# A change to a kernel

A Trainium2 kernel in raw Bass. Each change is traced through the code before it is run; then its result is given, and at the end why.

## The inputs

From the reference program:

~~~python
D_MODEL = 2048
BATCH = 1
SEQ = 256
DEPTH = 2
CHUNK = 64
N_EVEN = (DEPTH + 1) // 2
N_ODD = DEPTH // 2
POOL_WIDTH = D_MODEL // 2
POOL_WINDOWS = (2, 4, 8, 16)
POOL_GROUP = POOL_WIDTH // len(POOL_WINDOWS)
GLA_HEADS = 4
GLA_DV = (D_MODEL // 2) // GLA_HEADS
GLA_DK = GLA_DV // 2
GLA_GATE_RANK = 16
GLA_TAU = 16.0
OFF_Q = POOL_WIDTH
OFF_K = OFF_Q + GLA_HEADS * GLA_DK
OFF_V = OFF_K + GLA_HEADS * GLA_DK
OFF_R = OFF_V + GLA_HEADS * GLA_DV
OFF_LR = OFF_R + GLA_HEADS * GLA_DV
P_AB = OFF_LR + GLA_GATE_RANK
MIX_AB = POOL_WIDTH + GLA_HEADS * GLA_DV
ATT_HEADS = 16
ATT_HEAD_DIM = D_MODEL // ATT_HEADS
ATT_PAST_CHUNKS = 8
REL_CLIP = 256
FFN_DIM = 5504
CONV_WIDTH = 3
ALPHA = (2.0 * DEPTH) ** 0.25
BETA = (8.0 * DEPTH) ** -0.25
LN_EPS = 1e-5
kernel_name = "hybrid_pool_gla_chunkattn_deepnorm_adaln"
_drawn_inputs = setup_inputs
def setup_inputs(seed: int = 0) -> dict:
    key = jax.random.key(seed)
    ks = jax.random.split(key, 20)
    D = D_MODEL
    def nrm(k, shape, scale):
        return jax.random.normal(k, shape, jnp.float32) * scale
    return {
        "x": nrm(ks[0], (BATCH, SEQ, D), 1.0),
        "c": nrm(ks[1], (BATCH, D), 1.0),
        "w_ada": nrm(ks[2], (DEPTH, D, 6 * D), 0.2 * D ** -0.5),
        "b_ada": nrm(ks[3], (DEPTH, 6 * D), 0.01),
        "ln_g": 1.0 + nrm(ks[4], (DEPTH, 2, D), 0.02),
        "ln_b": nrm(ks[5], (DEPTH, 2, D), 0.02),
        "w_in_ab": nrm(ks[6], (N_EVEN, D, P_AB), D ** -0.5),
        "w_gate_lr": nrm(ks[7], (N_EVEN, GLA_GATE_RANK, GLA_HEADS * GLA_DK), GLA_GATE_RANK ** -0.5),
        "b_gate": nrm(ks[8], (N_EVEN, GLA_HEADS * GLA_DK), 0.1),
        "gla_norm_g": 1.0 + nrm(ks[9], (N_EVEN, GLA_HEADS * GLA_DV), 0.02),
        "w_pool": nrm(ks[10], (N_EVEN, len(POOL_WINDOWS), POOL_GROUP, POOL_GROUP), POOL_GROUP ** -0.5),
        "pool_scale": 1.0 + nrm(ks[11], (N_EVEN, POOL_WIDTH), 0.02),
        "w_out_ab": nrm(ks[12], (N_EVEN, MIX_AB, D), BETA * MIX_AB ** -0.5),
        "w_qkv": nrm(ks[13], (N_ODD, D, 3 * D), D ** -0.5),
        "rel_bias": nrm(ks[14], (N_ODD, ATT_HEADS, 2 * REL_CLIP + 1), 0.5),
        "w_o": nrm(ks[15], (N_ODD, D, D), BETA * D ** -0.5),
        "w_up": nrm(ks[16], (DEPTH, D, 2 * FFN_DIM), D ** -0.5),
        "conv_w": nrm(ks[17], (DEPTH, CONV_WIDTH, FFN_DIM), CONV_WIDTH ** -0.5),
        "conv_b": nrm(ks[18], (DEPTH, FFN_DIM), 0.02),
        "w_down": nrm(ks[19], (DEPTH, FFN_DIM, D), BETA * FFN_DIM ** -0.5),
    }
def setup_inputs(seed=0):
    import zlib
    import numpy as np
    out = dict(_drawn_inputs(seed))
    spreads = {}
    factors = {'b_ada': 5.477,
     'w_gate_lr': 3.425,
     'b_gate': 8.0,
     'gla_norm_g': 8.0,
     'pool_scale': 8.0,
     'conv_b': 8.0}
    for name, (base, spread) in spreads.items():
        noise = np.random.default_rng([zlib.crc32(name.encode()), seed]).standard_normal(out[name].shape)
        drawn = base * np.exp(spread * noise) if base else spread * noise
        out[name] = __import__('jax').numpy.asarray(drawn.astype(out[name].dtype))
    for name, factor in factors.items():
        out[name] = (out[name] * factor).astype(out[name].dtype)
    return out
~~~

## The kernel

This version passes the check below. Parts that the changes do not touch are left out, as marked.

~~~python
import concourse.bass as bass
from concourse import mybir
from contextlib import ExitStack
D = 2048
S = 256
P = 128
F = 5504
KT = D // P
NT = S // P
NCOL = 512
UNIT = 2048
CH = 64
POOL_W = D // 2
WINDOWS = (2, 4, 8, 16)
PG = POOL_W // len(WINDOWS)
GH, GDV, GDK, GRANK, GTAU = 4, 256, 128, 16, 16.0
OFF_Q = POOL_W
OFF_K = OFF_Q + GH * GDK
OFF_V = OFF_K + GH * GDK
OFF_R = OFF_V + GH * GDV
OFF_LR = OFF_R + GH * GDV
AH, AD = 16, 128
REL = 256
DEPTH = 2
ALPHA = (2.0 * DEPTH) ** 0.25
EPS = 1e-5
FT = F // P
# ... lines 28 to 31 left out
ADA_HALVES = KT // 2
CONST_COLS = 7 * P
BAND = 3 * P
def plan():
    four = (4, 4, 4, 4)
# ... lines 37 to 43 stand in the diff
        phases += [(layer, "up_a", FT_A // 2, four, 4),
                   (layer, "down_a", 4, (4, 4, 4, 4, 2, 2), 0 if last else 2),
                   (layer, "up_b", FT_B // 2 + 1, four, 0 if last else 5),
                   (layer, "down_b", 4, (4, 4, 4, 4, 4, 3), 0 if last else 2)]
    out, unit, chunk, block = {}, 0, 0, 8
    for layer, name, chunks, kts, blocks in phases:
# ... lines 50 to 55 left out
def build(nc, A, out):
# ... lines 57 to 60 left out
    PH = plan()
    ctx = ExitStack()
    with ctx:
# ... lines 64 to 74 left out
        ada_acc = place("ada_acc", [P, NCOL], region(NCOL * 4))
        gate = place("gate", [P, D], region(D * 4))
        r_u = region(2 * KT * S * 4)
        uhi = place("u_hi", [P, KT, S], r_u, f32r)
        ulo = place("u_lo", [P, KT, S], r_u + KT * S * 4, f32r)
# ... lines 80 to 86 left out
        mod = place("mod", [P, DEPTH * 96], region(DEPTH * 96 * 4))
# ... lines 88 to 113 left out
        w_lrh = place("w_lr_hi", [P, KT, GRANK], r_w + 40960 + 1024, f32r)
        w_lrl = place("w_lr_lo", [P, KT, GRANK], r_w + 40960 + 2048, f32r)
        lr = place("lr", [P, NT, GRANK], r_u + KT * S * 4 + 8 * S * 4 + 4096)
        lrT = place("lr_T", [GRANK, S], r_u + KT * S * 4 + 8 * S * 4 + 4096 + 128)
        w_g = place("w_gate", [GRANK, GH * GDK], r_s + 8192)
        acc_start = place("ada_acc_start", [P, NCOL], r_w + 40960)
# ... lines 120 to 126 stand in the diff
        prob = place("prob", [P, 2, 3 * P], r_s + 4096)
        probT = place("prob_T", [P, 2, 3 * P], r_s + 7168)
        def cst(i):
# ... lines 130 to 138 left out
        gbn = small[:, 64:112].rearrange("p (h s) -> p h s", h=8)
# ... lines 140 to 145 left out
        bank = [ctx.enter_context(nc.psum_tensor(f"bank{i}", [P, NCOL], f32)) for i in range(8)]
        T = bank[4:6]
        ada_p = bank[6]
        sems = {}
        def sem(name):
            if name not in sems:
                sems[name] = ctx.enter_context(nc.semaphore(name))
            return sems[name]
# ... lines 154 to 157 left out
        w_used = sem("w_used")
        acc_free = sem("acc_free")
# ... lines 160 to 162 left out
        a_out = sem("ada_out")
# ... lines 164 to 166 left out
        u32_done = sem("u32_done")
        u_hi_done = sem("u_hi_done")
        u_ready = sem("u_ready")
        U_FIRST, U_MIX, U_LN, U_ATT = 0, 8, {0: 16, 1: 24, 2: 48}, 32
        T_X, T_MIX, T_LN = 0, 8, {0: 16, 1: 24, 2: 32}
# ... lines 172 to 180 left out
        y_sum = sem("y_sum")
        y_done = sem("y_done")
        H0 = {"up_a": 0, "up_b": FT_A // 2}
# ... lines 184 to 196 stand in the diff
        block = ctx.enter_context(nc.Block())
        def pairs(e, lo, hi, body):
            n = (hi - lo) // 2
            assert 2 * n == hi - lo
# ... lines 201 to 203 left out
            elif n:
                with e.Fori(0, n) as i:
                    body(lo, i)
                    body(lo + 1, i)
        def ada_of(key, lo, c0, i):
            src = ADA.get((*key, lo))
            if src is None:
# ... lines 211 to 217 stand in the diff
        def unit_no(ph, c0, i, j):
            u = ph["unit"] + c0 * ph["n"] + j
            return u, u + 2 * ph["n"] * i
        def ada_rows(e, ns, acc, m, lo, hi):
            for r in range(lo, hi):
                half = r // 2
                if r % 2 == 0:
                    e.wait_ge(a_loaded[half % ADA_SLOTS], 32 * m + 16 * (half // ADA_SLOTS + 1))
                w = ada_w[:, half % ADA_SLOTS, r % 2, :]
                if r == 0:
                    ns.tensor_scalar(acc[:, :], w, silu_c[:, 0:1], None, ALU.mult).then_inc(a_step, 1)
                else:
                    e.wait_ge(a_step, m * KT + (A0 + r))
                    ns.scalar_tensor_tensor(acc[:, :], w, silu_c[:, r:r + 1], acc[:, :],
                                            ALU.mult, ALU.add).then_inc(a_step, 1)
        @block.sync
        def _(sp):
            def load_unit(ph, c0, i, j, halves):
                u, un = unit_no(ph, c0, i, j)
                sp.wait_ge(w_lo, un + 1)
                for dst, src in halves(raw[:, u % RAW_SLOTS, :]):
                    sp.dma_start(dst, src).then_inc(w_loaded[u % RAW_SLOTS], 16)
            def load_half(blk, half):
                layer, part, n, m = blk
                sp.wait_ge(a_step, m * KT + 2 * half + 2)
                w = A["w_ada"][layer].rearrange("(k p) (s n c) -> p k s n c", p=P, s=6, n=4)
                sp.dma_start(ada_w[:, half % ADA_SLOTS], w[:, 2 * half:2 * half + 2, part, n, :]
                             ).then_inc(a_loaded[half % ADA_SLOTS], 16)
            def phase(key, lo, hi, mix=False):
# ... lines 247 to 261 left out
                def body(c0, i):
                    beside, c = ada_of(key, lo, c0, i), 2 * i + c0
                    for j in range(ph["n"]):
                        k = ph["kts"][j]
                        if name in ("up_a", "up_b"):
                            load_unit(ph, c0, i, j, lambda r: [
                                (r.rearrange("p (k s f) -> p k s f", k=k, s=2)[:, :, s, :],
                                 w[:, 4 * j:4 * j + 4, s, c, :]) for s in range(2)])
                        else:
                            k0, cut = base + first[j], (k + 1) // 2
                            load_unit(ph, c0, i, j, lambda r: [
                                (r[:, a * NCOL:b * NCOL].rearrange("p (k n) -> p k n", n=NCOL),
                                 w[:, k0 + a:k0 + b, c, :]) for a, b in ((0, cut), (cut, k))])
                        if mix and j == 1 and c0 == lo and i == 0:
                            for blk in [GLA_FIRST] * (layer == 0) + [
                                    (*b, MIX_FIRST[layer] + n) for n, b in enumerate(MIX[layer])]:
                                for half in range(ADA_HALVES):
                                    load_half(blk, half)
                        if beside and j:
                            blk, row, n_rows = beside
                            so_far = after[ph["n"], n_rows // 2]
                            for half in range(so_far[j - 1], so_far[j]):
                                load_half(blk, row // 2 + half)
# ... lines 285 to 291 left out
            def gate_load(layer, part, uses):
                if uses:
                    sp.wait_ge(y_done, uses)
                sp.dma_start(gate[:, :], A["b_ada"][layer:layer + 1, part * D:(part + 1) * D].broadcast_to((P, D))
                             ).then_inc(sem("gate_in"), 16)
            def ln_load(s):
                layer, which = divmod(s, 2)
                if s:
                    sp.wait_ge(sem("ln_done"), s)
# ... lines 301 to 320 left out
            sp.dma_start(consts[:, :], A["consts"]).then_inc(sem("const_in"), 16)
            for half in range(ADA_HALVES):
                load_half((0, 0, 0, 0), half)
            row_list = [A["b_ada"][l] for l in range(DEPTH)]
            for l in range(DEPTH):
                row_list += [A["conv_w"][l, i] for i in range(3)] + [A["conv_b"][l]]
            row_list += [A["pool_scale"][0], A["gla_norm_g"][0]]
            for i, src in enumerate(row_list):
# ... lines 329 to 344 stand in the diff
            sp.dma_start(b_g[:, :], A["b_gate"][0:1, :].broadcast_to((P, GH * GDK))).then_inc(sem("gla_in"), 16)
            sp.dma_start(band[:, :, :], A["band"]).then_inc(sem("pool_in"), 16)
            for g in range(4):
                sp.dma_start(w_pool[:, g], A["w_pool"][0, g].rearrange("(k p) n -> p k n", p=P)
# ... lines 349 to 355 left out
            sp.wait_ge(sem("ln_done"), 2)
# ... lines 357 to 363 left out
            sp.wait_ge(sem("att_s"), AH)
# ... lines 365 to 368 left out
            for n in range(4):
                sp.wait_ge(sem("ln_chunk"), 13 + n)
                sp.dma_start(out_v[:, :, n * NCOL:(n + 1) * NCOL], x[:, :, n * NCOL:(n + 1) * NCOL]
                             ).then_inc(sem("out_done"), 16)
            sp.wait_ge(sem("out_done"), 4 * 16)
        @block.scalar
        def _(act):
            def hi_unit(ph, c0, i, j, width):
                u, un = unit_no(ph, c0, i, j)
                act.wait_ge(w_loaded[u % RAW_SLOTS], 32 * (u // RAW_SLOTS + 1) + 16 * ph["n"] * i)
                if u >= HL_SLOTS:
                    act.wait_ge(wh_used, un - 1)
                    act.wait_ge(w_lo, un + (RAW_SLOTS - 1))
                nc.scalar.activation(whi[:, u % HL_SLOTS, 0:width], raw[:, u % RAW_SLOTS, 0:width], ACT.Copy
                                     ).then_inc(w_hi, 1)
            def steps(key, lo, hi, mid=None, tail=None, more=True):
                ph = PH[key]
                def body(c0, i):
                    own = 2 if key[1] == "up_b" and c0 == 11 else ph["n"]
                    for j in range(2, own + 2):
                        if j >= own and not more and c0 == hi - 1:
                            continue
                        width = ph["kts"][j] * NCOL if j < own else UNIT
                        hi_unit(ph, c0, i, j, width)
                        if j == 2 and mid:
                            mid(c0, i)
                    if tail:
                        tail(c0, i)
                if hi - lo == 1 or not more:
                    for c in range(lo, hi):
                        body(c, 0)
                else:
                    pairs(act, lo, hi, body)
            def chunk_end(key, c0, i):
                ph = PH[key]
                own = 2 if key[1] == "up_b" and c0 == 11 else ph["n"]
                act.wait_ge(w_used, unit_no(ph, c0, i, own)[1])
            def copy_out(dst, key):
                def tail(c0, i):
                    chunk_end(key, c0, i)
                    for t in range(NT):
                        ins = nc.scalar.activation(dst(t, c0, i), bank[2 * (c0 % 2) + t][:, :], ACT.Copy)
                    ins.then_inc(acc_free, 1)
                return tail
            def piece(g, t, src, kt, scale=None, bias=None, src_sbuf=False):
                act.wait_ge(u_ready, g + 1)
                slot = t % 2 if isinstance(t, int) else 0
                for k in range(2):
                    ins = nc.scalar.activation(u32[:, slot, k * S:(k + 1) * S], src(k), ACT.Identity,
                                               scale=scale(k), bias=bias(k) if bias else 0.0)
                ins.then_inc(u32_done, 1)
                act.wait_ge(u32_done, g + 1)
                if not src_sbuf:
                    pass
                nc.scalar.activation(uhi[:, kt:kt + 2, :], u32[:, slot, :].rearrange("p (k s) -> p k s", k=2),
                                     ACT.Copy).then_inc(u_hi_done, 1)
            act.wait_ge(sem("c_T"), 1)
            nc.scalar.activation(silu_c[:, :], bank[2][:, 0:KT], ACT.Silu).then_inc(sem("silu_c"), 1)
            for v in range(8):
                act.wait_ge(t_full, T_X + v + 1)
# ... lines 429 to 453 stand in the diff
            act.wait_ge(acc_free, 2 + 8)
            for t in range(NT):
                nc.scalar.activation(z[:, t, OFF_R:OFF_LR], z[:, t, OFF_R:OFF_LR], ACT.Silu).then_inc(sem("silu_r"), 1)
            def pool_T(g):
                if g >= 2:
                    act.wait_ge(t_full, T_MIX + g - 1)
# ... lines 460 to 462 left out
            def mix_piece(v, col):
                act.wait_ge(t_full, T_MIX + v + 1)
                act.wait_ge(u_ready, U_MIX + v + 1)
# ... lines 466 to 469 left out
                act.wait_ge(t_free, 2 + T_MIX + v + 1)
                nc.scalar.activation(uhi[:, 2 * v:2 * v + 2, :], u32[:, v % 2, :].rearrange("p (k s) -> p k s", k=2),
                                     ACT.Copy).then_inc(u_hi_done, 1)
# ... lines 473 to 483 left out
            nc.scalar.activation(kdec[:, :, :], kdec[:, :, :], ACT.Exp, scale=-1.0).then_inc(sem("ls"), 1)
            act.wait_ge(sem("ls"), 2)
            nc.scalar.activation(kdec[:, :, :], kdec[:, :, :], ACT.Ln, bias=1.0).then_inc(sem("ls"), 1)
            act.wait_ge(sem("qk_T"), 1)
            for j in range(2):
                nc.scalar.activation(qdT[:, 2 * j:2 * j + 2, :], bank[j].rearrange("p (h s) -> p h s", h=2), ACT.Copy,
                                     scale=float(GDK) ** -0.5)
# ... lines 491 to 497 left out
            for j in range(2):
                nc.scalar.activation(bank[j][:, :], bank[2 + j][:, :], ACT.Exp, scale=-1.0).then_inc(sem("exp_b"), 1)
# ... lines 500 to 507 left out
            def ln_and_u(s, shift):
# ... lines 509 to 512 left out
                for v in range(8):
                    act.wait_ge(t_full, T_LN[s] + v + 1)
                    act.wait_ge(u_ready, U_LN[s] + v + 1)
# ... lines 516 to 524 left out
            def hidden(layer, name, c0, i, nf=2):
# ... lines 526 to 529 left out
                for k in range(nf):
                    ins = nc.scalar.activation(gc[:, k, :], T[1][:, k * S:(k + 1) * S], ACT.Identity,
                                               scale=cols[:, bass.ds(col + 2 * FT + k, 1)],
                                               bias=cols[:, bass.ds(col + 3 * FT + k, 1)])
# ... lines 534 to 539 left out
            def mlp(layer):
                for name in ("up_a", "up_b"):
# ... lines 542 to 549 left out
                    for c in range(last, last + 1):
                        if name == "up_b":
# ... lines 552 to 558 left out
                            ins.then_inc(acc_free, 1)
# ... lines 560 to 568 left out
            for s in range(AH + 3):
# ... lines 570 to 584 left out
                if s >= 3:
                    h = s - 3
                    act.wait_ge(sem("att_o"), h + 1)
                    nc.scalar.activation(uhi[:, h, :], bank[2 + h % 2][:, 0:S], ACT.Copy).then_inc(u_hi_done, 1)
# ... lines 589 to 593 left out
        def _(dve):
# ... lines 595 to 599 left out
            def lo_unit(ph, c0, i, j, width):
                u, un = unit_no(ph, c0, i, j)
                dve.wait_ge(w_hi, un + 1)
                if u >= HL_SLOTS:
                    dve.wait_ge(w_used, un - 1)
                nc.vector.tensor_tensor(wlo[:, u % HL_SLOTS, 0:width], raw[:, u % RAW_SLOTS, 0:width],
                                        whi[:, u % HL_SLOTS, 0:width].bitcast(f32), ALU.subtract).then_inc(w_lo, 1)
            def ada_evac(blk):
                layer, part, n, m = blk
                dve.wait_ge(a_sum, m + 1)
                if part in (2, 5):
                    dve.wait_ge(sem("gate_in"), 16 * GATE_NO[layer, part])
                    to = gate[:, bass.ds(n * NCOL, NCOL)]
                    nc.vector.scalar_tensor_tensor(to, ada_p[:, :], 1.0, to, ALU.add, ALU.add).then_inc(a_out, 1)
                else:
                    at = bass.ds(n * 4 + (96 * layer + KT * part), 4)
                    nc.vector.scalar_tensor_tensor(mod[:, at], ada_p[:, 0:4], 1.0 if part in (1, 4) else 0.0,
                                                   cols[:, at], ALU.add, ALU.add).then_inc(a_out, 1)
            mixed = {0: 0, 1: 0}
            def mix_rows(layer, n):
                for r in range(mixed[layer], mixed[layer] + n):
                    k, row = divmod(r, KT)
                    ada_rows(dve, nc.vector, mix_accs[layer][k], MIX_FIRST[layer] + k, row, row + 1)
                mixed[layer] += n
            def ada_evac_mix(layer):
                dve.wait_ge(a_sum, MIX_FIRST[layer] + len(MIX[layer]))
                for part in sorted({b[1] for b in MIX[layer]}):
                    mine = [k for k, b in enumerate(MIX[layer]) if b[1] == part]
                    to = 96 * layer + KT * part + 4 * MIX[layer][mine[0]][2]
# ... lines 629 to 632 left out
                ins.then_inc(a_out, len(MIX[layer]))
            def steps(key, lo, hi, mid=None, tail=None, more=True):
                ph = PH[key]
                split = {(4, 16): (6, 5, 5, 0), (4, 8): (3, 3, 2, 0), (6, 8): (2, 2, 2, 1, 1, 0)}
                def body(c0, i):
                    beside = ada_of(key, lo, c0, i)
                    own = 2 if key[1] == "up_b" and c0 == 11 else ph["n"]
                    for j in range(2, own + 2):
                        if j < own or more or c0 != hi - 1:
                            lo_unit(ph, c0, i, j, ph["kts"][j] * NCOL if j < own else UNIT)
                        if j == 2 and mid:
                            mid(c0, i)
                        if beside:
                            blk, row, n_rows = beside
                            now = split[ph["n"], n_rows]
                            row += sum(now[:j - 2])
                            ada_rows(dve, nc.vector, ada_acc, blk[3], row, row + now[j - 2])
                    if tail:
                        tail(c0, i)
                    if beside and beside[1] + beside[2] == KT:
                        ada_evac(beside[0])
# ... lines 654 to 658 left out
            def u_lo(g, dst_kt, slot):
                dve.wait_ge(u_hi_done, g + 1)
                nc.vector.tensor_tensor(ulo[:, dst_kt, :], u32[:, slot, :].rearrange("p (k s) -> p k s", k=2),
                                        uhi[:, dst_kt, :].bitcast(f32), ALU.subtract).then_inc(u_ready, 1)
            def y_out(key, first, stats):
                ph = PH[key]
                def tail(c0, i):
                    y = Y0[key] + c0 + 2 * i
                    cs = bass.ds(2 * NCOL * i + c0 * NCOL, NCOL)
                    dve.wait_ge(w_used, unit_no(ph, c0, i, ph["n"])[1])
# ... lines 669 to 671 left out
                    ins.then_inc(acc_free, 1)
                    dve.wait_ge(acc_free, ph["chunk"] + c0 + 2 * i + 3)
# ... lines 674 to 683 left out
                    else:
                        nc.vector.tensor_copy(t1[:, 0:1], mod[:, 0:1]).then_inc(y_done, 1)
# ... lines 686 to 693 left out
            def layer_norm(s, last):
# ... lines 695 to 716 left out
                if not last:
# ... lines 718 to 720 left out
                    nc.vector.tensor_copy(t1[:, 0:1], mod[:, 0:1]).then_inc(sem("ln_done"), 1)
# ... lines 722 to 763 left out
            nc.vector.memset(var[:, 0:1], 0.0).then_inc(a_out, 1)
            nc.vector.memset(var[:, 1:2], 0.0).then_inc(u_ready, 2)
            nc.vector.memset(sd[:, 0:1], 0.0).then_inc(t_free, 2)
            nc.vector.memset(sd[:, 1:2], 0.0).then_inc(acc_free, 2)
            nc.vector.memset(rs[:, 0:1], 0.0).then_inc(h_mul, 1)
            def start_acc(b):
                return acc_start if b % 2 else ada_acc
            dve.wait_ge(sem("silu_c"), 1)
            ada_rows(dve, nc.vector, ada_acc, 0, 0, KT)
            dve.wait_ge(sem("rows_T"), 1)
            nc.vector.tensor_copy(cols[:, 0:2 * 96 + 4 * FT], bank[0][:, 0:2 * 96 + 4 * FT]).then_inc(sem("cols_in"), 1)
# ... lines 775 to 795 stand in the diff
                                    ).then_inc(sem("lr_lo"), 1)
            ada_rows(dve, nc.vector, ada_acc, GLA_FIRST[3], 0, KT)
            dve.wait_ge(sem("lr"), 1)
            nc.vector.tensor_copy(lr[:, :, :], bank[7][:, 0:NT * GRANK].rearrange("p (t r) -> p t r", t=NT)
# ... lines 800 to 804 left out
            def mix_lo(v):
                u_lo(U_MIX + v, slice(2 * v, 2 * v + 2), v % 2)
# ... lines 807 to 826 left out
            dve.wait_ge(t_full, T_MIX + 4)
# ... lines 828 to 844 left out
            dve.wait_ge(sem("sc_zero"), 1)
            for t in range(NT):
                for h in range(GH):
# ... lines 848 to 854 stand in the diff
                                            bank[j].rearrange("p (h v) -> p h v", h=2))
            link(ins)
            for c in (1, 2):
                for h in range(GH):
                    to = state[:, 1, h, :] if c == 1 else state3[:, h, :]
                    ins = nc.vector.scalar_tensor_tensor(to, state[:, c - 1, h, :], decay[:, h, c:c + 1],
                                                         bank[2 * c + h // 2][:, (h % 2) * GDV:(h % 2 + 1) * GDV],
                                                         ALU.mult, ALU.add)
# ... lines 863 to 873 stand in the diff
            link(ins)
            nc.vector.tensor_scalar(gvar, gmv[:, :, 1], EPS, None, ALU.add).then_inc(sem("gla_var"), 1)
            dve.wait_ge(sem("gla_var"), 1)
            rstd(gvar, gsd, grs, gt, "gla_var", "gla_sd", 1)
            dve.wait_ge(sem("silu_r"), 2)
# ... lines 879 to 885 stand in the diff
                for t in range(NT):
                    o = z[:, t, OFF_Q + h * GDV:OFF_Q + (h + 1) * GDV]
# ... lines 888 to 896 stand in the diff
            layer_norm(1, False)
            steps((1, "qkv"), 0, 4)
            steps((1, "qkv"), 4, 8)
            steps((1, "qkv"), 8, 12)
            for s in range(1, AH + 3):
# ... lines 902 to 923 left out
                if s >= 3:
                    h = s - 3
                    dve.wait_ge(u_hi_done, U_ATT + h + 1)
                    nc.vector.tensor_tensor(ulo[:, h, :], bank[2 + h % 2][:, 0:S], uhi[:, h, :].bitcast(f32),
                                            ALU.subtract).then_inc(u_ready, 1)
# ... lines 929 to 933 left out
        def _(pe):
            def unit(ph, c0, i, j, parts, u_of, first, last, banks, after=None, late=None):
                u, un = unit_no(ph, c0, i, j)
                pe.wait_ge(w_hi, un + 1)
                if after is not None:
                    pe.wait_ge(u_ready, after)
# ... lines 940 to 942 left out
                for n, (k, kt) in enumerate(parts):
                    if late is not None and kt == late[0]:
                        pe.wait_ge(h_lo, late[1])
# ... lines 946 to 958 left out
                ins.then_inc(w_used, 1)
            def ada_sum_mix(layer):
                m = MIX_FIRST[layer]
                pe.wait_ge(a_step, (m + len(MIX[layer])) * KT + A0)
                pe.wait_ge(a_out, m + 1)
                to = ada_p if layer == 0 else T[0]
                for n, acc in enumerate(mix_accs[layer]):
                    for q in range(4):
                        ins = nc.tensor.matmul(to[:, 4 * n + q:4 * n + q + 1], acc[:, q * P:(q + 1) * P],
                                               ones[:, 0:1], start=True, stop=True)
                ins.then_inc(a_sum, len(MIX[layer]))
            def ada_sum(blk, acc=ada_acc):
                layer, part, n, m = blk
                pe.wait_ge(a_step, m * KT + (A0 + KT))
                pe.wait_ge(a_out, m + 1)
                if part in (2, 5):
                    ins = nc.tensor.matmul(ada_p[:, :], ones, acc[:, :], start=True, stop=True)
                else:
                    for q in range(4):
# ... lines 978 to 984 stand in the diff
                    small = key[1] == "up_b" and c0 == 11
                    n = 2 if small else ph["n"]
# ... lines 987 to 992 stand in the diff
                        if j == 0 and mid:
                            mid(c0, i)
                    beside = ada_of(key, lo, c0, i)
                    if beside and beside[1] + beside[2] == KT:
# ... lines 997 to 1002 stand in the diff
                q = H_LAYER * layer + H0[name] + c0 + 2 * i
                pe.wait_ge(acc_free, PH[layer, name]["chunk"] + c0 + 2 * i + 3)
# ... lines 1005 to 1011 left out
            def mlp(layer, u_from):
                for name in ("up_a", "up_b"):
# ... lines 1014 to 1024 left out
                    kt = 2 * last
                    chunks((layer, "down" + name[2:]), 0, 4, u_of=(hhi, hlo), late=(kt, done))
                    u_from = None
            def channels_T(src, base, v):
                pe.wait_ge(t_free, base + v + 1)
                for k in range(2):
                    for t in range(NT):
                        ins = nc.tensor.transpose(T[v % 2][:, k * S + t * P:k * S + (t + 1) * P], src(t, 2 * v + k), ident)
                ins.then_inc(t_full, 1)
# ... lines 1034 to 1040 left out
            for i, size in enumerate(sizes[:-1]):
                if i == 6:
                    at = 0
                to = bank[0 if i < 6 else 1]
                ins = nc.tensor.transpose(to[:, at:at + size], rows[0:size, i, :], ident[0:size, 0:size])
                at += size
            ins.then_inc(sem("rows_T"), 1)
            ada_sum((0, 0, 0, 0))
# ... lines 1049 to 1058 stand in the diff
                for kt in range(KT):
                    uh, ul = uhi[:, kt, t * P:(t + 1) * P], ulo[:, kt, t * P:(t + 1) * P]
                    to = bank[7][:, t * GRANK:(t + 1) * GRANK]
                    nc.tensor.matmul(to, uh, w_lrh[:, kt, :], start=kt == 0, stop=False)
                    nc.tensor.matmul(to, uh, w_lrl[:, kt, :], start=False, stop=False)
# ... lines 1064 to 1066 left out
            pe.wait_ge(acc_free, 2 + 8)
# ... lines 1068 to 1076 left out
            def pool_map(g):
                pe.wait_ge(t_free, T_MIX + g + 1)
# ... lines 1079 to 1095 left out
            pe.wait_ge(a_out, MIX_FIRST[0] + 1)
# ... lines 1097 to 1123 left out
            pe.wait_ge(t_free, 2 + T_MIX + 4)
            for c in range(3):
                t, r = c // 2, slice(c % 2 * CH, (c % 2 + 1) * CH)
                for h in range(GH):
                    ins = nc.tensor.matmul(bank[2 * c + h // 2][:, (h % 2) * GDV:(h % 2 + 1) * GDV],
                                           kdec[r, t, h * GDK:(h + 1) * GDK],
                                           z[r, t, OFF_V + h * GDV:OFF_V + (h + 1) * GDV], start=True, stop=True)
            ins.then_inc(sem("outer"), 1)
            pe.wait_ge(sem("scores_out"), 1)
# ... lines 1133 to 1139 stand in the diff
                        if c:
                            st = state[:, c - 1, h, :] if c < 3 else state3[:, h, :]
                            r = slice(c % 2 * CH, (c % 2 + 1) * CH)
# ... lines 1143 to 1153 stand in the diff
                    channels_T(lambda t, k: x[:, t, k * P:(k + 1) * P], T_LN[s], v)
            ln_T(0)
            mlp(0, 2 + U_LN[0])
            ln_T(1)
            chunks((1, "qkv"), 0, 4, u_from=2 + U_LN[1])
# ... lines 1159 to 1161 left out
            pe.wait_ge(acc_free, 2 + C_QKV)
            pe.wait_ge(t_free, 2 + T_LN[1] + 8)
            pe.wait_ge(a_out, MIX_FIRST[1] + 1)
            pe.wait_ge(sem("toep_in"), 16)
            for s in range(AH + 3):
# ... lines 1167 to 1188 left out
                if 2 <= s <= AH + 1:
# ... lines 1190 to 1193 left out
                    for j in range(3):
                        to = (0, P, 2 * P)[(0, 1, 2)[j]]
# ... lines 1196 to 1199 left out
                if s >= 3:
                    h = s - 3
                    pe.wait_ge(sem("att_pT_out"), h + 1)
                    if h >= 2:
                        pe.wait_ge(u_ready, 2 + U_ATT + h - 1)
# ... lines 1205 to 1209 left out
            pe.wait_ge(u_ready, 2 + U_ATT + AH)
# ... lines 1211 to 1248 left out
~~~

## The check

Each version is built for the chip and then run in the instruction-level simulator with its race detector on. The run must end, and the outputs must be finite and agree with the reference within bounds. A version can fail by a data race, a semaphore race, a deadlock, NaN or inf, wrong values, a read of memory that it has not written, or a refusal by the build. The simulator fills memory that was never written with NaN and refuses most reads of bytes that still belong to an earlier tile. The race detector takes semaphore waits and drains, with what follows from them, as order. Queue order serves between TensorE's matmuls and transposes, except in the row-tile case below; on another engine it does not order a compute instruction's write after an earlier compute instruction's read, whatever the distance. It also counts as data races, when nothing orders them, two engines on one PSUM bank and 32-partition quadrant, reads included; two matmuls from different row tiles of one tiling mode into one bank and quadrant; and two Pool instructions in which different Q7 cores both read or both write the same 16 partitions, the cores being counted from each operand's start partition. A wait on an engine's compute instruction covers its earlier compute instructions. Most reads of SBUF or PSUM bytes last written under another tensor's name are refused, padding included.

## Change 1, to the kernel above

~~~diff
--- before.py
+++ after.py
@@ -37,7 +37,7 @@
     phases = []
     for layer in range(DEPTH):
         if layer % 2 == 0:
-            phases += [(layer, "in", 8, four, 4), (layer, "mix", 0, four, 6), (layer, "out", 4, four, 2)]
+            phases += [(layer, "in", 8, four, 3), (layer, "mix", 0, four, 7), (layer, "out", 4, four, 2)]
         else:
             phases += [(layer, "qkv", 12, four, 6), (layer, "mix", 0, four, 3), (layer, "o", 4, four, 2)]
         last = layer == DEPTH - 1
@@ -120,7 +120,7 @@
         acc_gla = place("ada_acc_gla", [P, 8, NCOL], r_aux)
         acc_att = [place("ada_acc_att0", [P, NCOL], r_s + 10240),
                    place("ada_acc_att1", [P, NCOL], r_u + (KT - 2) * S * 4)]
-        mix_accs = {0: [acc_gla[:, 7, :], ada_acc] + [acc_gla[:, k, :] for k in range(3)], 1: [ada_acc] + acc_att}
+        mix_accs = {0: [acc_gla[:, 7, :], ada_acc] + [acc_gla[:, k, :] for k in range(4)], 1: [ada_acc] + acc_att}
         b_g = place("b_gate", [P, GH * GDK], r_s + 10240)
         dT = place("pool_T", [P, 2, 2, S], r_s + 4096)
         qkT = place("qk_T", [P, 2, 2 * S], r_s)
@@ -184,13 +184,13 @@
         H_LAYER = FT_A // 2 + FT_B // 2 + 1
         Y0 = {(0, "out"): 0, (0, "down_a"): 4, (0, "down_b"): 8, (1, "o"): 12, (1, "down_a"): 16,
               (1, "down_b"): 20}
-        ADA = {(0, "in", 0): (0, 2, 0, 1), (0, "in", 4): (0, 2, 2, 1), (0, "out", 0): (0, 4, 2, 1),
+        ADA = {(0, "in", 2): (0, 2, 0, 1), (0, "in", 4): (0, 2, 1, 1), (0, "out", 0): (0, 4, 2, 1),
                (0, "up_a", 1): (0, 5, 0, 1), (0, "down_a", 0): (1, 1, 0, 1), (0, "up_b", 1): (1, 0, 0, 1),
                (0, "up_b", 9): (1, 4, 0, 1),
                (0, "down_b", 0): (1, 1, 2, 1), (1, "qkv", 0): (1, 3, 0, 1), (1, "qkv", 4): (1, 2, 0, 1),
                (1, "qkv", 8): (1, 2, 2, 1), (1, "o", 0): (1, 3, 2, 1), (1, "up_a", 1): (1, 5, 0, 1)}
-        MIX = {0: [(0, 3, 1), (0, 3, 2), (0, 3, 3), (0, 4, 0), (0, 4, 1)], 1: [(1, 4, n) for n in range(1, 4)]}
-        GLA_FIRST = (0, 3, 0, PH[0, "mix"]["block"])
+        MIX = {0: [(0, 3, 0), (0, 3, 1), (0, 3, 2), (0, 3, 3), (0, 4, 0), (0, 4, 1)], 1: [(1, 4, n) for n in range(1, 4)]}
+        GLA_FIRST = (0, 2, 3, PH[0, "mix"]["block"])
         MIX_FIRST = {0: PH[0, "mix"]["block"] + 1, 1: PH[1, "mix"]["block"]}
         GATE_NO = {(0, 2): 1, (0, 5): 2, (1, 2): 3, (1, 5): 4}
         ROW_SRC = 13
@@ -211,7 +211,7 @@
                 return None
             layer, part, n0, rate = src
             at = i if rate == 1 else 2 * i + (c0 - lo)
-            before = lo // 2 if rate == 1 else lo
+            before = lo // 2 - (key[1] == "in") if rate == 1 else lo
             rows_here = KT // 2 * rate
             return ((layer, part, n0 + at, PH[key]["block"] + before + at),
                     (c0 - lo) * rows_here if rate == 1 else 0, rows_here)
@@ -329,16 +329,20 @@
                 sp.dma_start(rows[0:src.shape[0] // P, i, :], src.rearrange("(r c) -> r c", c=P)
                              ).then_inc(sem("rows_in"), 16)
             for half in range(ADA_HALVES):
-                load_half((0, 0, 1, 1), half)
+                load_half((0, 1, 0, 1), half)
             sp.dma_start(x[:, :, :], A["x"][0].rearrange("(t p) n -> p t n", p=P)).then_inc(sem("x_in"), 16)
-            for n in (2, 3):
-                for half in range(ADA_HALVES):
-                    load_half((0, 0, n, n), half)
-            with sp.Fori(0, 4) as n:
-                for half in range(ADA_HALVES):
-                    load_half((0, 1, n, n + 4), half)
+            w_in = A["w_in_ab"][0][:, 0:OFF_LR].rearrange("(k p) (c n) -> p k c n", p=P, n=NCOL)
+            for g in range(4):
+                for b in (2 * g, 2 * g + 1):
+                    if g:
+                        for half in range(ADA_HALVES):
+                            load_half((0, b % 2, b // 2, b), half)
+                for c in range(2):
+                    load_unit(PH[0, "in"], 0, 0, 2 * g + c, lambda r: [
+                        (r[:, a * NCOL:(a + 2) * NCOL].rearrange("p (k n) -> p k n", n=NCOL),
+                         w_in[:, 4 * g + a:4 * g + a + 2, c, :]) for a in (0, 2)])
             gate_load(0, 2, 0)
-            phase((0, "in"), 0, 4)
+            phase((0, "in"), 2, 4)
             sp.dma_start(w_lr[:, :, :], A["w_in_ab"][0][:, OFF_LR:OFF_LR + GRANK].rearrange("(k p) n -> p k n", p=P)
                          ).then_inc(sem("lr_in"), 16)
             sp.dma_start(w_g[:, :], A["w_gate_lr"][0]).then_inc(sem("gla_in"), 16)
@@ -429,25 +433,32 @@
                 nc.scalar.activation(xT[:, 2 * v:2 * v + 2, :], T[v % 2].rearrange("p (k s) -> p k s", k=2), ACT.Copy
                                      ).then_inc(t_free, 1)
             act.wait_ge(t_free, 2 + T_X + 8)
-            with act.Fori(0, 4) as n:
-                act.wait_ge(a_out, n + 6)
+            ph_in = PH[0, "in"]
+            for n in range(4):
+                act.wait_ge(a_out, 2 * n + 3)
                 for b in range(2):
-                    g = 2 * n + b
-                    act.wait_ge(u_ready, g + 1)
+                    v = 2 * n + b
+                    act.wait_ge(u_ready, v + 1)
                     for k in range(2):
-                        kt = 4 * n + (2 * b + k)
+                        kt = 2 * v + k
                         ins = nc.scalar.activation(u32[:, b, k * S:(k + 1) * S], xT[:, kt, :], ACT.Identity,
-                                                   scale=mod[:, bass.ds(kt + KT, 1)], bias=mod[:, bass.ds(kt, 1)])
+                                                   scale=mod[:, kt + KT:kt + KT + 1], bias=mod[:, kt:kt + 1])
                     ins.then_inc(u32_done, 1)
-                    act.wait_ge(u32_done, g + 1)
-                    nc.scalar.activation(uhi[:, bass.ds(4 * n + 2 * b, 2), :],
+                    act.wait_ge(u32_done, v + 1)
+                    nc.scalar.activation(uhi[:, 2 * v:2 * v + 2, :],
                                          u32[:, b, :].rearrange("p (k s) -> p k s", k=2), ACT.Copy
                                          ).then_inc(u_hi_done, 1)
-            hi_unit(PH[0, "in"], 0, 0, 0, UNIT)
-            hi_unit(PH[0, "in"], 0, 0, 1, UNIT)
+                for c in range(2):
+                    hi_unit(ph_in, 0, 0, 2 * n + c, UNIT)
             def z_at(t, c0, i):
                 return z[:, t, bass.ds(2 * NCOL * i + c0 * NCOL, NCOL)]
-            steps((0, "in"), 0, 4, tail=copy_out(z_at, (0, "in")))
+            for c in range(2):
+                hi_unit(ph_in, 2, 0, c, UNIT)
+                act.wait_ge(w_used, 7 + c)
+                for t in range(NT):
+                    ins = nc.scalar.activation(z_at(t, c, 0), bank[2 * c + t][:, :], ACT.Copy)
+                ins.then_inc(acc_free, 1)
+            steps((0, "in"), 2, 4, tail=copy_out(z_at, (0, "in")))
             steps((0, "in"), 4, 8, tail=copy_out(z_at, (0, "in")))
             act.wait_ge(sem("lr_in"), 16)
             nc.scalar.activation(w_lrh[:, :, :], w_lr[:, :, :], ACT.Copy).then_inc(sem("lr_hi"), 1)
@@ -775,21 +786,19 @@
             nc.vector.tensor_copy(cols[:, 2 * 96 + 4 * FT:n_cols], bank[1][:, 0:n_cols - 2 * 96 - 4 * FT]
                                   ).then_inc(sem("cols_in"), 1)
             dve.wait_ge(sem("cols_in"), 2)
-            with dve.Fori(0, 2) as i:
-                for b in (1, 2):
-                    ada_rows(dve, nc.vector, start_acc(b), b + 2 * i, 0, KT)
-                    ada_evac((0, 0, b - 1 + 2 * i, b - 1 + 2 * i))
-            for b in range(5, 10):
+            for b in range(1, 10):
                 if b < 8:
                     ada_rows(dve, nc.vector, start_acc(b), b, 0, KT)
-                if b >= 6:
-                    for v in (2 * (b - 6), 2 * (b - 6) + 1):
+                if b <= 8:
+                    ada_evac((0, (b - 1) % 2, (b - 1) // 2, b - 1))
+                if b >= 3 and b % 2:
+                    for v in (b - 3, b - 2):
                         u_lo(v, slice(2 * v, 2 * v + 2), v % 2)
-                if b <= 8:
-                    ada_evac((0, 1, b - 5, b - 1))
-            lo_unit(PH[0, "in"], 0, 0, 0, UNIT)
-            lo_unit(PH[0, "in"], 0, 0, 1, UNIT)
-            steps((0, "in"), 0, 4)
+                    for v in (b - 3, b - 2):
+                        lo_unit(PH[0, "in"], 0, 0, v, UNIT)
+            lo_unit(PH[0, "in"], 2, 0, 0, UNIT)
+            lo_unit(PH[0, "in"], 2, 0, 1, UNIT)
+            steps((0, "in"), 2, 4)
             steps((0, "in"), 4, 8)
             dve.wait_ge(sem("lr_hi"), 1)
             nc.vector.tensor_tensor(w_lrl[:, :, :], w_lr[:, :, :], w_lrh[:, :, :].bitcast(f32), ALU.subtract
@@ -848,7 +857,7 @@
                     ins = nc.vector.copy_predicated(scT[:, t, h, :], sum_inc.bitcast(i32),
                                                     bank[6 + t][:, h * P:(h + 1) * P])
             ins.then_inc(sem("scores_out"), 1)
-            mix_rows(0, 14)
+            mix_rows(0, 10)
             dve.wait_ge(sem("outer"), 1)
             for j in range(2):
                 ins = nc.vector.tensor_copy(state[:, 0, 2 * j:2 * j + 2, :],
@@ -863,11 +872,11 @@
                 if c == 1:
                     link(ins)
             ins.then_inc(sem("states"), 1)
-            mix_rows(0, 14)
+            mix_rows(0, 10)
             dve.wait_ge(sem("gla_o"), 1)
             for q in range(8):
                 t, h = divmod(q, GH)
-                ins = nc.vector.bn_stats(gbn[:, q, :], bank[2 * t + h // 2][:, (h % 2) * GDV:(h % 2 + 1) * GDV])
+                ins = nc.vector.bn_stats(gbn[:, q, :], bank[4 + 2 * t + h // 2][:, (h % 2) * GDV:(h % 2 + 1) * GDV])
             link(ins)
             for q in range(8):
                 ins = nc.vector.bn_aggr(gmv[:, q, :], gbn[:, q, :])
@@ -879,7 +888,7 @@
             for q in range(8):
                 t, h = divmod(q, GH)
                 ins = nc.vector.scalar_tensor_tensor(
-                    z[:, t, OFF_Q + h * GDV:OFF_Q + (h + 1) * GDV], bank[2 * t + h // 2][:, (h % 2) * GDV:(h % 2 + 1) * GDV],
+                    z[:, t, OFF_Q + h * GDV:OFF_Q + (h + 1) * GDV], bank[4 + 2 * t + h // 2][:, (h % 2) * GDV:(h % 2 + 1) * GDV],
                     gmv[:, q, 0:1], z[:, t, OFF_R + h * GDV:OFF_R + (h + 1) * GDV], ALU.subtract, ALU.mult)
             link(ins)
             for h in range(GH):
@@ -888,9 +897,10 @@
                     ins = nc.vector.tensor_scalar(o, o, grs[:, t * GH + h:t * GH + h + 1], None, ALU.mult)
                 ins.then_inc(sem("y_b"), 1)
             dve.wait_ge(sem("y_b"), 4)
+            for v in range(4, 8):
+                mix_rows(0, 6)
+                mix_lo(v)
             ada_evac_mix(0)
-            for v in range(4, 8):
-                mix_lo(v)
             steps((0, "out"), 0, 4, tail=y_out((0, "out"), True, True))
             layer_norm(0, False)
             mlp(0)
@@ -978,7 +988,7 @@
                         ins = nc.tensor.matmul(ada_p[:, q:q + 1], acc[:, q * P:(q + 1) * P], ones[:, 0:1],
                                                start=True, stop=True)
                 ins.then_inc(a_sum, 1)
-            def chunks(key, lo, hi, u_of=(uhi, ulo), u_from=None, mid=None, late=None):
+            def chunks(key, lo, hi, u_of=(uhi, ulo), u_from=None, mid=None, late=None, before=None):
                 ph = PH[key]
                 start = [sum(ph["kts"][:j]) for j in range(ph["n"])]
                 def body(c0, i):
@@ -987,6 +997,8 @@
                     pe.wait_ge(acc_free, ph["chunk"] + c0 + 2 * i + 1)
                     banks = bank[2 * (c0 % 2):2 * (c0 % 2) + 2]
                     for j in range(n):
+                        if before and j == before[0] and c0 == lo and i == 0:
+                            before[1]()
                         k0, kn = (8 * j, 8) if small else (start[j], ph["kts"][j])
                         unit(ph, c0, i, j, [(k, k0 + k) for k in range(kn)], u_of, j == 0, j == n - 1, banks,
                              None if u_from is None else u_from + (k0 + kn) // 2, late)
@@ -997,6 +1009,9 @@
                         ada_sum(beside[0])
                 if hi - lo == 1:
                     body(lo, 0)
+                elif before:
+                    for c in range(lo, hi):
+                        body(lo + (c - lo) % 2, (c - lo) // 2)
                 else:
                     pairs(pe, lo, hi, body)
             def hidden_T(layer, name, c0, i, nf=2):
@@ -1049,10 +1064,16 @@
             pe.wait_ge(sem("x_in"), 16)
             for v in range(8):
                 channels_T(lambda t, k: x[:, t, k * P:(k + 1) * P], T_X, v)
-            for b in range(1, 8):
-                ada_sum((0, b // 4, b % 4, b), acc_start if b % 2 else ada_acc)
             pe.wait_ge(sem("cols_in"), 2)
-            chunks((0, "in"), 0, 4, u_from=2 + U_FIRST)
+            for b in range(1, 10):
+                if b < 8:
+                    ada_sum((0, b % 2, b // 2, b), acc_start if b % 2 else ada_acc)
+                if b >= 3 and b % 2:
+                    g = (b - 3) // 2
+                    for c in range(2):
+                        unit(PH[0, "in"], 0, 0, 2 * g + c, [(k, 4 * g + k) for k in range(4)], (uhi, ulo), g == 0,
+                             g == 3, bank[2 * c:2 * c + 2], 2 + U_FIRST + 2 * g + 2)
+            chunks((0, "in"), 2, 4)
             chunks((0, "in"), 4, 8)
             pe.wait_ge(sem("lr_lo"), 1)
             for t in range(NT):
@@ -1133,7 +1154,7 @@
             pe.wait_ge(sem("states"), 1)
             for t in range(NT):
                 for h in range(GH):
-                    to = bank[2 * t + h // 2][:, (h % 2) * GDV:(h % 2 + 1) * GDV]
+                    to = bank[4 + 2 * t + h // 2][:, (h % 2) * GDV:(h % 2 + 1) * GDV]
                     ins = nc.tensor.matmul(to, scT[:, t, h, :], z[:, t, OFF_V + h * GDV:OFF_V + (h + 1) * GDV],
                                            start=True, stop=False, skip_group_check=True)
                     for c in (2 * t, 2 * t + 1):
@@ -1143,11 +1164,12 @@
                             ins = nc.tensor.matmul(to[r, :], qdT[:, h, c * CH:(c + 1) * CH], st, start=False,
                                                    stop=True, skip_group_check=True)
             ins.then_inc(sem("gla_o"), 1)
-            for v in range(4, 8):
-                pe.wait_ge(sem("y_b"), v - 3)
-                channels_T(lambda t, k: z[:, t, OFF_Q + (k - 8) * P:OFF_Q + (k - 7) * P], T_MIX, v)
-            ada_sum_mix(0)
-            chunks((0, "out"), 0, 4, u_from=2 + U_MIX)
+            def y_b_T():
+                for v in range(4, 8):
+                    pe.wait_ge(sem("y_b"), v - 3)
+                    channels_T(lambda t, k: z[:, t, OFF_Q + (k - 8) * P:OFF_Q + (k - 7) * P], T_MIX, v)
+                ada_sum_mix(0)
+            chunks((0, "out"), 0, 4, u_from=2 + U_MIX, before=(2, y_b_T))
             def ln_T(s):
                 for v in range(8):
                     pe.wait_ge(sem("ln_chunk"), 4 * s + v // 2 + 1)
~~~

### Trace

1. Hunks in diff order.
- `plan`: the "in" block count goes 4 to 3 and "mix" goes 6 to 7.
- `mix_accs[0]` gains `acc_gla[:, 3, :]`, making six accumulators.
- The `ADA`, `MIX` and `GLA_FIRST` tables are renumbered, and `ada_of` subtracts 1 for "in".
- SP interleaves modulation blocks with weight units 0..7.
- ACT interleaves u pieces with `hi_unit`, then copies out chunks 0 and 1 explicitly.
- DVE interleaves rows, evacuations, `u_lo` and `lo_unit`.
- `mix_rows` counts become 10, 10 and 4×6. The GLA output moves to banks 4..7.
- PE: `chunks` gains `before`; ada sums alternate with units; the y_b transposes move inside "out".

2. Block numbers. Startup uses m=0..7. For ("in",2), `before = 2//2 - 1 = 0`, giving m=8, n=0. For ("in",4), `before = 1`, giving m=9, 10 with n=1, 2. `GLA_FIRST` has m=8+3=11 and n=3. MIX takes 12..17, and "out" starts at 11+7=18. Part 2 is covered once for n=0..3, part 3 by MIX n=0..3, and part 4 by MIX n=0, 1 plus "out" n=2, 3. Nothing is missing or repeated. `gate_load(0, 2, 0)` precedes phase (2,4), so the `gate_in` wait of block 8 can be met.

3. Row total. The old five blocks were 80 rows, of which 28 are printed as 14+14, so the hidden calls make 52. The new total is 52+10+10+24=96=6·16. `ada_sum_mix` therefore reaches its `a_step` target. It writes `ada_p` columns 0..23, and `a_out` rises by 6. This closes.

4. Does the SP startup block itself? The constants fit four raw slots: 32 per unit, `16*n*i` per pair, and an initial `w_lo` of 4. Units 0..3 pass at once. Unit 4 waits for `w_lo` 5, which is `lo_unit` 0 at DVE b=3. That iteration needs only blocks up to 3, all queued before it in g=1. Unit 6 waits for 7, reached at b=5, with block 5 loaded in g=2. Unit 8 waits for 9, reached at b=7, and blocks 6 and 7 are loaded earlier. No cycle arises.

5. DVE, PE and ACT trips. `a_out` starts at 1.
- b=1: rows 1 go to `acc_start`, then block 0 is evacuated (a_out=2). PE sum 1 waits for 2.
- b=2: rows 2 go to `ada_acc`. The read of block 0 was ordered by the `a_sum` wait. Block 1 is evacuated (3).
- ACT n=0 waits for 2·0+3=3 and reads mod columns 0..3 and 16..19, which are blocks 0 and 1.
- b=3: block 2 is evacuated (4), PE sum 3 waits for 4, and `u_lo(0)`, `u_lo(1)` make `u_ready` 4. PE units 0 and 1 wait for 2+0+0+2=4.
- b=5: ACT n=1 waits for 5, met by the evacuation of block 3. `hi_unit` 2 needs unit 0 used, issued at PE b=3 before any b=5 dependency.
- b=8: block 7 is evacuated (9). ACT n=3 waits for 9. At b=9 `u_lo(6)` and `u_lo(7)` make `u_ready` 10, equal to PE's 2+6+2.

PE sum 8 later waits for a_out 9, which holds. This closes.

6. Unit contents. Unit 2g+c takes k rows 4g..4g+3 of column chunk c. Each half is `[P, 2, 512]`, two DMAs of 16. PE uses `4*g + k`, with start only at g=0 and stop at g=3. Four accumulation groups stay open, one in each of banks 0 to 3, while sums write bank 6. The Trainium skill's PSUM page says a start clears bits only over its own bank's zero region, so partial sums survive.

7. Could units 0 and 1 write banks still being read? Banks 0 and 1 are covered by `pe.wait_ge(sem("cols_in"), 2)`. ACT's Silu read of bank 2 is followed by `silu_c`, then DVE rows and `a_step`, on which PE waits. This closes.

8. Handoff to chunk 2. ACT waits for `w_used` 7 for chunk 0 (unit 6) and 8 for chunk 1 (unit 7), reading banks 0/1 and 2/3. `acc_free` becomes 3 and then 4. PE chunk 2 waits for 0+2+1=3 and chunk 3 for 4. `hi_unit` and `lo_unit` cover 8 and 9, and `steps` continues with 10..17. Every unit appears once.

9. Aliases at startup. `acc_start` sits at `r_w + 40960`. `w_lr` shares that neighbourhood and is loaded right after phase (2,4). The last units of that phase wait for late `lo_unit`s, which themselves wait for `w_used` beyond unit 7, so PE's read of block 7 is past. Raw slots 0 and 1 are now loaded before g=1. The preceding half-load of block 1 waits until part of its rows ran, which DVE does after `cols_in`, so `rows` has been consumed. The placement of `xT` is left out. ACT now writes `whi` and DVE `wlo` before the last `xT` read, so an alias there would fail; no printed line shows one. z is written only after the last piece.

10. GLA output in banks 4..7. The outer products used banks 0..5, and DVE reads them before `states`. The scores in banks 6 and 7 are read before `scores_out`. PE waits for both. Within each bank one head finishes before the next head's start. bn_stats and the product read `4 + 2*t + h//2`, matching the writer.

11. Early "out" units. Units 0 and 1 write banks 0 and 1 after `gla_o`; DVE's earlier reads there are ordered by `states`, and its current reads are in 4..7. They read u tiles 0..7, guarded by `u_ready` 2+8+2 and then 2+8+4, which are the pool pieces. The weights were prepared by the two trailing units of "in". Before j=2, `y_b_T` runs; its T writes to banks 4 and 5 wait for `y_b` 1, after the linked product reads. The sum into bank 6 follows the same wait.

12. Does the y_b section lock? PE's transpose v=4 needs only `y_b` and a free T bank. ACT piece 4 needs `u_ready` from `mix_lo(2)`. DVE runs six rows and then `mix_lo(4)`, and later pieces follow two behind. `ada_sum_mix` comes after v=7, and `ada_evac_mix` after DVE's last rows. Unit j=2 waits for `mix_lo(5)`, issued before the evacuation. SP loads the mix blocks after unit j=1, before j=2. This closes.

13. `acc_gla[:, 3, :]` is first written at row 80, after `dve.wait_ge(sem("y_b"), 4)`. PE's GLA reads ended at `gla_o`, and row 0 writes before later rows read. What else shares `r_aux` is left out, but GLA work is finished then. The unrolled `chunks` visits (0,0), (1,0), (0,1), (1,1), with unit numbers unchanged.

14. Weighing. No count, bank or order fails in the printed lines. The riskiest new access is the GLA output in banks 4..7 against scores and T, closed by the `scores_out`, `states` and `y_b` waits. The remaining doubt is the hidden placement of `xT` and `r_aux`. The forecast is a pass.

Verdict before the run: it passes the check (chance of passing: 82 in 100).

### Result

The version passed the check.

## Why change 1 passed

A near version deadlocked:

~~~text
DeadlockException: Deadlock detected!
simulate(): machine quiescent with 14 timeline(s) still parked — deadlock:
  Core 0: DVE waits for PE, PE waits for DVE.
  The program has branches, so an instruction said to be still to come may never run.
  Core 0: DVE is stuck at I-6250 (TensorScalarPtr, kernel.py:641): ada_summed (Sem114) is 12 and must be >= 18. PE I-10585 (Matmult, kernel.py:976) would add 6, but comes 24 instructions after I-10561, where PE is stuck; 12 more instructions would add to it.
  Core 0: PE is stuck 
~~~

From that version to this one (the hunks that bear on the fault; 6 others are left out):

~~~diff
--- before.py
+++ after.py
@@ -858,5 +858,5 @@
                                                     bank[6 + t][:, h * P:(h + 1) * P])
             ins.then_inc(sem("scores_out"), 1)
-            mix_rows(0, 14)
+            mix_rows(0, 10)
             dve.wait_ge(sem("outer"), 1)
             for j in range(2):
@@ -873,9 +873,9 @@
                     link(ins)
             ins.then_inc(sem("states"), 1)
-            mix_rows(0, 14)
+            mix_rows(0, 10)
             dve.wait_ge(sem("gla_o"), 1)
             for q in range(8):
                 t, h = divmod(q, GH)
-                ins = nc.vector.bn_stats(gbn[:, q, :], bank[2 * t + h // 2][:, (h % 2) * GDV:(h % 2 + 1) * GDV])
+                ins = nc.vector.bn_stats(gbn[:, q, :], bank[4 + 2 * t + h // 2][:, (h % 2) * GDV:(h % 2 + 1) * GDV])
             link(ins)
             for q in range(8):
@@ -898,7 +898,8 @@
                 ins.then_inc(sem("y_b"), 1)
             dve.wait_ge(sem("y_b"), 4)
+            for v in range(4, 8):
+                mix_rows(0, 6)
+                mix_lo(v)
             ada_evac_mix(0)
-            for v in range(4, 8):
-                mix_lo(v)
             steps((0, "out"), 0, 4, tail=y_out((0, "out"), True, True))
             layer_norm(0, False)
~~~

The easiest break was the row count. `MIX[0]` now holds six blocks, and `ada_sum_mix` waits for `(m + len(MIX[layer])) * KT + A0`, that is 18·16 + A0 with m = 12. DVE must therefore issue 6·16 = 96 rows. The passing five-block kernel needed 80 and printed 14 + 14, so the left-out calls give 52. Here 52 + 10 + 10 + 4·6 = 96, and the line that completes it is `mix_rows(0, 6)` in the loop before `ada_evac_mix(0)`.

The near version kept 14 + 14 and lacked that loop. It reached 80 rows, 16 short, so the sixth accumulator was never filled. DVE then stood at `dve.wait_ge(a_sum, MIX_FIRST[layer] + len(MIX[layer]))`. The message shows this as 12 against 18. The awaited Matmult "would add 6" and comes 24 instructions after PE's stuck point, which fits the 6·4 matmuls of `ada_sum_mix`. The text on PE's own wait is cut off, so its wait on `a_step` is likely, by the count. The rule comes from the code: a wait needs increments that add up to at least the value it names.

The move to banks 4..7 and the early "out" units are a separate reordering. They hold through the `scores_out`, `states`, `gla_o` and `y_b` waits.

On a chip. No chip run of this version is shown, and a pass in the simulator leaves that open.

The trace in hindsight. Step 3 decided it: 52 + 10 + 10 + 24 = 96 = 6·16, the count that the near version misses by 16. Step 14 ranks the GLA banks as riskiest, while the known failure was this count. 

Steps 4 and 9 recount correctly with four modulation slots: the last half of block 1 waits for 32, eight rows into that block, and so after `cols_in`. Step 12's piece and `mix_lo` counts also hold.

Steps 9 and 13 leaned on left-out placements of `xT` and of whatever shares `r_aux`. Step 12 leaned on the left-out call that passes `mix`. The pass settles these doubts for the simulator only.

To carry over. When a change adds a block to a list whose length sets a semaphore target, sum every partial call that supplies the increments, deriving the hidden share from the passing version, and compare the total with the new target.
